# A change to a kernel

A Trainium2 kernel in raw Bass. Each change is traced through the code before it is run; then its result is given, and at the end why.

## The inputs

From the reference program:

~~~python
D_MODEL = 1024
BATCH = 1
SEQ = 256
DEPTH = 1
LRU_WIDTH = 512
LRU_BLOCKS = 8
LRU_BLOCK_DIM = LRU_WIDTH // LRU_BLOCKS
LRU_C = 8.0
CONV_WIDTH = 4
GDN_HEADS = 4
GDN_DK = 128
GDN_DV = 128
GDN_CHUNK = 64
SB_HEADS = 8
SB_DH = 64
SB_BLOCK = 128
GLA_HEADS = 4
GLA_DK = 128
GLA_DV = 128
GLA_GATE_RANK = 16
GLA_TAU = 16.0
GLA_CHUNK = 16
N_BRANCHES = 4
BRANCH_WIDTH = 512
N_EXPERTS = 16
N_GROUPS = 4
EXPERTS_PER_GROUP = N_EXPERTS // N_GROUPS
TOP_K = 2
D_EXPERT = 512
LN_EPS = 1e-5
NORM_EPS = 1e-6
DN_ALPHA = (2 * DEPTH) ** 0.25
DN_BETA = (8 * DEPTH) ** -0.25
IN_SPLITS = (
    LRU_WIDTH,
    3 * GDN_HEADS * GDN_DK,
    GDN_HEADS,
    GDN_HEADS,
    GDN_HEADS * GDN_DV,
    3 * SB_HEADS * SB_DH,
    GLA_HEADS * (2 * GLA_DK + GLA_DV),
    GLA_GATE_RANK,
    GLA_HEADS * GLA_DV,
    N_BRANCHES * D_MODEL,
)
D_IN = sum(IN_SPLITS)
_first_inputs = first_inputs
_narrow_inputs = first_inputs
DEPTH_2 = 2
N_MIXERS = 2
N_LAYERS_A = (DEPTH_2 + 1) // 2
def setup_inputs(seed=0):
    out = dict(first_inputs(seed))
    for name, value in second_inputs(seed + 1).items():
        if name != "x":
            out[name + "_2"] = value
    return out
def setup_inputs(seed=0):
    import zlib
    import numpy as np
    out = dict(_drawn_inputs(seed))
    spreads = {}
    factors = {'ada_b_2': 6.74,
     'pre_norm_2': 7.525,
     'post_norm_2': 8.0,
     'diff_lambda_2': 8.0,
     'diff_subln_2': 8.0}
    for name, (base, spread) in spreads.items():
        noise = np.random.default_rng([zlib.crc32(name.encode()), seed]).standard_normal(out[name].shape)
        drawn = base * np.exp(spread * noise) if base else spread * noise
        out[name] = __import__('jax').numpy.asarray(drawn.astype(out[name].dtype))
    for name, factor in factors.items():
        out[name] = (out[name] * factor).astype(out[name].dtype)
    return out
~~~

## The kernel

This version passes the check below. Parts that the changes do not touch are left out, as marked.

~~~python
import math
from collections import Counter
from contextlib import ExitStack
import numpy as np
import concourse.bass as bass
from concourse import mybir
F32 = mybir.dt.float32
I32 = mybir.dt.int32
F32R = mybir.dt.float32r
ALU = mybir.AluOpType
ACT = mybir.ActivationFunctionType
AX = mybir.AxisListType
S = 256
D = 1024
DT = D // 128
# ... lines 16 to 19 left out
SLOTS = 128 * TILES
RUNS = TILES * IN_GROUP
D_FF = 2752
A_IN, DIFF_IN = 1736, 3072
TOPK = 64
DN_ALPHA = 2 ** 0.25
LN_EPS, EPS = 1e-5, 1e-6
BIG = 1e30
LAM_INIT = 0.8 - 0.6 * math.exp(-0.3 * 1)
R = 6
UNIT = 2048
N_MOD = 9 * D
N_COLS = N_MOD // 128
# ... lines 33 to 42 stand in the diff
    0, 512, 2048, 2056, 2568, 4104, 5640, 5656, 6168)
V_CONV_A, V_CONV_AB, V_BA, V_BX, V_LAM, V_BGLA, V_NB, V_ND, V_SUB, V_CONV_B, V_C, V_LN_G, V_LN_B = (
    0, 16, 20, 24, 28, 32, 36, 37, 38, 40, 88, 96, 104)
BRANCH_ORDER = [0, 2, 3, 1]
PROJ_UNITS = {"a": 2, "b": 8, "c": 6, "d": 8}
STEPS = [("proj", w, u) for w in "abcd" for u in range(PROJ_UNITS[w])]
def _put(after, steps):
    k = STEPS.index(after) + 1
    STEPS[k:k] = steps
_put(("proj", "a", 1), [("cols",), ("small",), ("a_conv",)])
_put(("proj", "b", 3), [("angles",)])
_put(("proj", "b", 7), [("a_gates",)])
_put(("proj", "c", 0), [("a_mult",)])
# ... lines 56 to 58 left out
for n in reversed(range(EARLY_ADA)):
    _put([s for s in STEPS if s[0] == "proj"][2 + n * 17 // EARLY_ADA], [("ada", n)])
def _weave(steps, tiles):
    out, put = [], 0
    for n, s in enumerate(steps):
        out.append(s)
        while put < len(tiles) and put * len(steps) < (n + 1) * len(tiles):
            out.append(tiles[put])
            put += 1
    return out + tiles[put:]
_MERGE = [("merge", k) for k in range(4 * DT)]
_put(("proj", "d", 6), [("c_z", 0)])
STEPS.append(_MERGE[0])
for hp in range(4):
# ... lines 73 to 79 stand in the diff
STEPS += _weave([(s, lv, half) for lv in range(1, 6) for s in ("b_y", "b_xy") for half in range(2)]
                + [("b_uw",)] + [(s, c) for c in range(4) for s in ("b_w", "b_o")] + [("b_end",)],
                _MERGE[20:22])
STEPS += _MERGE[22:32]
def ada_source(A, layer, k):
    w = A["ada_w_2"][layer]
    if k < 32:
        return w[k % 8 * 128:k % 8 * 128 + 128, k // 8 * 2048:k // 8 * 2048 + 2048].rearrange("(t p) n -> p t n", p=128), 1, 2048
    return w[(k - 32) * 256:(k - 32) * 256 + 256, 8192:9216].rearrange("(t p) n -> p t n", p=128), 2, 1024
def expert_units():
    out = []
    for s in range(RUNS + 1):
        if s < RUNS:
# ... lines 93 to 96 left out
def weight_loads(A):
    out = []
    def cols(w, c0, n):
        for c in range(c0, c0 + n, 256):
            m = min(256, n)
            c = min(c, c0 + n - m)
            out.append((w[:, c:c + m].rearrange("(t p) n -> p t n", p=128), w.shape[0] // 128, m, 128))
    def rows(w, r0, n):
        m = max(n // 128, 1)
        p = min(n, 128)
        out.append((w[r0:r0 + n, :].rearrange("(t p) n -> p t n", p=p), m, w.shape[1], p))
    def square(w):
        for r in range(0, D, 256):
            rows(w, r, 256)
    w_in, w_branch = A["w_in"][0], A["w_branch"][0]
    for c, n in ((C_A, 512), (C_GDN, 1536), (C_GATE_B, 512), (C_SB, 1536), (C_GLA, 1536), (C_GATE_D, 512)):
        cols(w_in, c, n)
    projections, out = out, []
    ada_at = set()
    def ada(layer, n):
        ada_at.add(len(out))
        out.append((*ada_source(A, layer, ADA_ORDER[layer][n]), 128))
# ... lines 119 to 131 stand in the diff
    marks = {"moe": len(out), "ada": ada_at}
    out += expert_units()
    for layer in range(2):
        for half in range(2):
            if half:
                mix = "dsa" if layer == 0 else "diff"
# ... lines 138 to 144 stand in the diff
            g, u, d = (A["ffn_w_%s_2" % k][layer][half] for k in ("gate", "up", "down"))
            for c in range(0, D_FF, 256):
                c = min(c, D_FF - 256)
                cols(g, c, 256)
                cols(u, c, 256)
                rows(d, c, 256)
    return out, marks
class Line:
    def __init__(self, eng, sem, own):
        self.eng, self.sem, self.own = eng, sem, own
        self.sent, self.seen = Counter(), Counter()
    def done(self, ins, name=None):
        name = name or self.own
# ... lines 158 to 169 left out
def build(nc, A, out):
    ctx = ExitStack()
    sems = {}
    def sem(name):
        if name not in sems:
            sems[name] = ctx.enter_context(nc.semaphore("s_" + name))
        return sems[name]
# ... lines 177 to 181 left out
    expert_at = {u: moe + k for k, u in enumerate(expert_units())}
    split_runs = [(marks[l, h], 3 * FF_GROUPS) for l in range(2) for h in range(2)]
    attention_runs = [(marks["attention", 0], -(-A_IN // 256)), (marks["attention", 1], DIFF_IN // 256)]
    for n in range(len(loads)):
        if any(a <= n < a + k for a, k in [(moe, len(expert_at))] + split_runs + attention_runs):
            split_no[n] = len(split_no)
    for first in (split_runs[0][0], split_runs[2][0]):
        k = split_no[first]
        split_no[first + 3], split_no[first + 4], split_no[first + 2] = k + 2, k + 3, k + 4
    lo_at = {n: 2 * (k + 1) for n, k in split_no.items()}
    def lo_wait(eng, n, r=0, back=0):
        eng.wait_ge(sem("w_lo"), r * 12 + (lo_at[n] - back))
    def is_wide(n):
        return any(a <= n < a + k and (n - a) % 3 < 2 for a, k in split_runs)
    mod = nc.dram_tensor("modulation", (2, N_MOD), F32, kind="Internal").ap()
    mod_raw = nc.dram_tensor("modulation_raw", (2, N_MOD), F32, kind="Internal").ap()
    def raw_rows(layer, q):
# ... lines 199 to 205 stand in the diff
        w_lo = buf("w_lo", 128, R, UNIT, dt=F32R, ctx=m0)
        m0.close()
        ring = buf("ring", 128, R, UNIT)
        xs = buf("xs", 128, 2, D)
        xT = buf("xT", 128, DT, S)
        rowbc = buf("rowbc", 128, 4, D)
        ident = buf("ident", 128, 128)
        ones256 = buf("ones256", 128, S)
        ones = ones256[:, 0:128]
        lamb = buf("lamb", 128, S)
        wr = buf("wr", 128, DT, 16)
        router_bias = buf("router_bias", 128, 16)
        ada_row = buf("ada_row", 128, 512)
        cols = buf("cols", 128, 128)
# ... lines 220 to 235 left out
        wsm = buf("wsm", 128, DT, 24, ctx=m0)
# ... lines 237 to 298 left out
        x_hi = buf("x_hi", 128, DT, S, dt=F32R, ctx=m0)
        x_lo = buf("x_lo", 128, DT, S, dt=F32R, ctx=m0)
# ... lines 301 to 318 left out
        y_hi = buf("y_hi", 128, D, dt=F32R, ctx=m1)
        y_lo = buf("y_lo", 128, D, dt=F32R, ctx=m1)
# ... lines 321 to 334 left out
        proj = buf("proj", 128, 2, DIFF_IN, ctx=m2)
        h = buf("h", 128, 2, D, ctx=m2)
# ... lines 337 to 340 left out
        qiT = proj[:, 0, 2048:3072].rearrange("p (a b) -> p a b", b=S)
        score = h[:, 0, 0:256]
        rl = h[:, 0, 256:512]
        wk = h[:, 0, 512:1024].rearrange("p (a b) -> p a b", b=S)
        sq_o = h[:, :, :].rearrange("p a b -> p (a b)")
        acc = merged[:, :, :].rearrange("p (i t) s -> p i (t s)", i=2)
        run_silu = silu[:, :, :].rearrange("p a b -> p (a b)")
        run_h = hid[:, :, :].rearrange("p a b -> p (a b)")
        block = ctx.enter_context(nc.Block())
        AFTER = ((3, 4), (5,), (6, 7), (8,))
        LAST_AFTER = ((3,), (4,))
        FIRST_AFTER = ((3, 4), (5,)), ((3, 4), (2, 5))
# ... lines 353 to 359 stand in the diff
            return P[:, bank:bank + 2, :].rearrange("p a b -> p (a b)")
        def halves(bank0):
            return P[:, bank0:bank0 + 2, :].rearrange("p b (h s) -> p (b h) s", s=S)
        @block.sync
        def _(sp):
            sp.dma_start(xs[:, :, :], A["x"][0].rearrange("(i p) d -> p i d", p=128)).then_inc(sem("x_here"), 16)
            passed, after_unit = Counter(), []
            for n in range(len(loads)):
                if moe <= n < moe + len(expert_at):
                    name, run, half = loads[n]
                    done = {"w_gate": "gate_out", "w_up": "up_out", "w_down": "down_out"}[name]
                    used, now = ("half_used", passed["half_used"] + 1) if half == 0 else (done, run + 1)
                else:
                    used = "wide_used" if is_wide(n) else "ada_used" if n in marks["ada"] else "unit_used"
                    now = passed[used] + 1
                passed[used] = now
                after_unit.append((used, now))
# ... lines 377 to 380 left out
            for n, load in enumerate(loads):
# ... lines 382 to 397 left out
        def _(pool):
            g = Line(pool, sem, "pool")
            def select(ap, pattern, base, mult, op=ALU.is_ge, fill=0.0):
                g.done(pool.affine_select(out=ap, in_=ap, compare_op=op, fill=fill, base=base, pattern=pattern,
# ... lines 402 to 423 left out
            for c, name, n in ((V_CONV_AB, "conv_a_b", 4), (V_BA, "rg_b_a", 4), (V_BX, "rg_b_x", 4),
                               (V_LAM, "rg_lambda", 4), (V_BGLA, "gla_b_gate", 4), (V_NB, "gdn_norm_w", 1),
                               (V_ND, "gla_norm_w", 1), (V_SUB, "diff_subln_2", 1), (V_C, "c_2", 8), (V_LN_G, "ln1_g", 8), (V_LN_B, "ln1_b", 8)):
                tiles.append((c, A[name][0].rearrange("(t p) -> t p", p=128), n))
            for c, src, n in tiles:
                load(rowst[c:c + n, :], src, "rows_here")
            load(wsm[:, :, 0:8], A["w_in"][0][:, C_BETA:C_BETA + 8].rearrange("(t p) n -> p t n", p=128), "small_here")
            load(wsm[:, :, 8:24], A["w_in"][0][:, C_LR:C_LR + 16].rearrange("(t p) n -> p t n", p=128), "small_here")
# ... lines 432 to 437 left out
            for k, name in enumerate(("rg_w_a", "rg_w_x")):
# ... lines 439 to 456 left out
                b = 1 << lv
                v = masks[:, lv, :].rearrange("p (n two b) -> p n two b", two=2, b=b)[:, :, 1, :]
                g.done(pool.memset(v, 1.0))
                select(v, [[-2 * b, 64 // b], [0, b]], 0, 1)
                select(v, [[2 * b, 64 // b], [0, b]], b - 1, -1)
            g.done(pool.memset(small[:, 64:72], 1.0))
            for b in range(4):
                select(small[:, 64 + b:65 + b], [[0, 1]], -32 * b, 1)
                select(small[:, 64 + b:65 + b], [[0, 1]], 32 * b + 15, -1)
            g.done(pool.tensor_tensor(small[:, 64:66], small[:, 64:66], small[:, 66:68], ALU.add))
            g.done(pool.tensor_tensor(parity[:, 0:1], small[:, 64:65], small[:, 65:66], ALU.add))
            g.done(pool.tensor_scalar(parity[:, 1:2], parity[:, 0:1], -1.0, -1.0, ALU.add, ALU.mult))
# ... lines 469 to 478 stand in the diff
                pool.dma_start(mod[layer].rearrange("(p q) -> p q", q=128), modr[:, layer, :]).then_inc(sem("mod_stored"), 16)
# ... lines 480 to 485 stand in the diff
            pool.wait_ge(sem("mixed"), 1)
            g.done(pool.iota(iota_i[:, :], [[1, SLOTS]], 0, channel_multiplier=0))
            g.done(pool.tensor_copy(slot_no[:, :], iota_i[:, :]))
            g.done(pool.iota(iota_i[:, 0:TILES], [[128, TILES]], 0, channel_multiplier=1))
            g.done(pool.tensor_copy(own_no[:, :], iota_i[:, 0:TILES]))
            g.mark("masks")
            for k in range(EARLY, ADA_QUADS):
                store_quad(0, k)
            load_modr(0)
            load(adab[:, :, :], A["ada_b_2"].rearrange("l (p q) -> p l q", q=128), "modr_here")
            store_mod(0)
            def mod_row(layer, k):
                return mod[layer][k * D:k * D + D]
# ... lines 499 to 503 left out
                    pool.wait_ge(sem("route_psum"), 1)
                load(pre_scale, mod_row(layer, 3 * sub + 1).partition_broadcast(128), "pre_here")
                load(pre_rows[:, 1, :], A["pre_norm_2"][layer][sub].partition_broadcast(128), "pre_here")
                g.see("pre_scaled")
                load(pre_shift, mod_row(layer, 3 * sub).partition_broadcast(1), "shift_here")
            load_pre(0)
            for n in range(6):
                layer, sub = n // 3, n % 3
                g.see("post_free")
                load(rowbc[:, 0, :], A["post_norm_2"][layer][sub].partition_broadcast(128), "post_here")
                load(rowbc[:, 1, :], mod_row(layer, 3 * sub + 2).partition_broadcast(128), "post_here")
                if n == 2:
                    store_mod(1)
# ... lines 517 to 523 stand in the diff
        def _(pe):
            t = Line(pe, sem, "pe")
            unit = [0]
            def take(ahead=0):
                n = unit[0]
                unit[0] += 1
                pe.wait_ge(sem("unit%d" % (n % R)), 16 * (n // R + 1))
                return ring[:, n % R, :]
            def mm(o, l, r, start=True, stop=True, **kw):
                return pe.matmul(o, l, r, start=start, stop=stop, **kw)
            def mm3(o, l, r, start, stop):
                mm(o, l[0], r[0], start, False)
                mm(o, l[0], r[1], False, False)
# ... lines 537 to 565 left out
            def square_out(lhs, name, turn_first):
# ... lines 567 to 571 left out
                for u in range(2):
                    w = take().rearrange("p (m n) -> p m n", n=D)
# ... lines 574 to 577 left out
                last = [take().rearrange("p (m n) -> p m n", n=D) for _ in range(2)]
# ... lines 579 to 588 left out
            def tile_cm(w, c, n=128):
# ... lines 590 to 592 left out
                for d in range(DT):
                    x = mm(P[:, k % 2, 0:S], w[:, d, c:c + 128], xT[:, d, :], start=d == 0, stop=d == DT - 1)
                t.tell(x, "proj")
                return x
            def tiles_tm(w, n=256):
                for i in range(2):
# ... lines 599 to 601 left out
                    for d in range(DT):
                        x = mm(P[:, k % 2, 0:n], xT[:, d, i * 128:i * 128 + 128], w[:, d, :],
                               start=d == 0, stop=d == DT - 1)
# ... lines 605 to 617 left out
            def p_small():
                pe.wait_ge(sem("small_here"), 64)
                for i in range(2):
                    for d in range(DT):
                        mm(P[:, 2, 8 * i:8 * i + 8], xT[:, d, i * 128:i * 128 + 128], wsm[:, d, 0:8],
                           start=d == 0, stop=d == DT - 1)
                for d in range(DT):
                    x = mm(P[0:16, 3, 0:S], wsm[:, d, 8:24], xT[:, d, :], start=d == 0, stop=d == DT - 1)
                t.tell(x, "small_psum")
            def p_proj(which, u):
                if which in "cd" and u in (4, 5):
# ... lines 629 to 640 left out
            def p_b_norm():
                t.see("squares")
                pe.wait_ge(sem("ada_out"), EARLY)
# ... lines 644 to 646 left out
            def p_c_z(hp):
                if hp == 0:
                    t.see("a_done")
                    pe.wait_ge(sem("b_rs"), 1)
                    pe.wait_ge(sem("proj_out"), 2 * sum(PROJ_UNITS[w] for w in "abc"))
# ... lines 652 to 667 left out
                    pe.wait_ge(sem("y2"), hp)
                for s in range(2):
                    r = slice(64 * s, 64 * s + 64)
                    c = (2 * hp + s) * 64
                    mm(P[r, 6, 0:S], sb_v[:, 0, c:c + 64], c_w[:, hp % 2, s, 0:S])
                    x = mm(P[r, 6, 128:S], sb_v[:, 1, c:c + 64], c_w[:, hp % 2, s, S:384], start=False,
                           skip_group_check=True)
                t.tell(x, "c_o")
            def p_d_gate():
                pe.wait_ge(sem("wup_here"), 16)
                for c in range(4):
                    x = mm(P[:, 2 + c // 2, (c % 2) * S:(c % 2) * S + S], wup[:, c * 128:c * 128 + 128], lrT[:, :])
                t.tell(x, "d_psum")
# ... lines 681 to 686 stand in the diff
                        x = mm(P[:, 4 + i, hh * 128:hh * 128 + 128], gl_k[:, hh, r], gl_q[:, hh, r])
                t.tell(x, "d_psum")
                for i in range(2):
                    for hh in range(4):
                        x = pe.transpose(P[:, 6 + i, hh * 128:hh * 128 + 128], d_kd[:, hh, i * 128:i * 128 + 128], ident[:, :])
                t.tell(x, "d_psum")
            def p_d_intra():
                t.see("d_am")
                for hh in range(4):
                    for i in range(2):
                        o = (hh % 2) * S + i * 128
                        mm(P[:, 4 + hh // 2, o:o + 128], gl_v[:, i, hh * 128:hh * 128 + 128], d_at[:, 4 * i + hh, :],
                           start=(hh % 2 == 0 and i == 0), skip_group_check=True)
# ... lines 700 to 804 left out
            def p_merge(k):
                n, d = BRANCH_ORDER[k // DT], k % DT
# ... lines 807 to 816 left out
                for c in range(DT):
                    mm(P[:, k % 2, 0:S], held["g"][:, c, (d % 2) * 128:(d % 2) * 128 + 128], xT[:, c, :],
                           start=c == 0, stop=c == DT - 1)
                for c in range(4):
                    x = mm(P[:, k % 2, S:2 * S], held["w"][:, c, (d % 4) * 128:(d % 4) * 128 + 128], yT[n][:, c, :],
                           start=c == 0, stop=c == 3)
                t.tell(x, "branch_psum")
            def p_ada(n, layer=0):
                unit_no = ADA_ORDER[layer][n]
                q = min(unit_no // 8, 4)
                k = QUADS[layer].index(q)
                d = unit_no % 8 if q < 4 else 2 * (unit_no - 32)
# ... lines 829 to 836 stand in the diff
                               w[:, dd, j * 512:j * 512 + 512], start=d + dd == 0, stop=d + dd == 7)
                t.tell(x, "ada_used")
            late_ada = [EARLY_ADA]
            def fill_ada(count):
                for _ in range(count):
                    p_ada(late_ada[0])
                    late_ada[0] += 1
            pe_steps = {"cols": p_cols, "small": p_small, "proj": p_proj, "a_gates": p_a_gates, "b_norm": p_b_norm,
                        "c_z": p_c_z, "c_cum": p_c_cum, "c_out": p_c_out, "d_gate": p_d_gate, "d_attn": p_d_attn,
                        "d_intra": p_d_intra, "d_chunk": p_d_chunk, "d_end": p_d_end, "b_rows": p_b_rows,
                        "b_kk": p_b_kk, "b_nat": p_b_nat, "b_y": p_b_y, "b_xy": p_b_xy, "b_uw": p_b_uw, "b_w": p_b_w,
                        "b_o": p_b_o, "b_end": p_b_end, "merge": p_merge, "ada": p_ada}
            def first_mixer():
# ... lines 850 to 852 left out
                for step, *which in STEPS:
                    if step in pe_steps:
                        pe_steps[step](*which)
                pe.wait_ge(sem("merged"), 4 * DT)
# ... lines 857 to 859 left out
            def one_tile(o, i, w, arriving=False):
                r = slice(i * 128, i * 128 + 128)
                for d in range(DT):
# ... lines 863 to 866 left out
                for d in range(DT):
                    if arriving and d % 4 == 0:
                        t.see("x_lo")
                    x = mm(o, x_lo[:, d, r], w[0][:, d, :], start=False, stop=d == DT - 1)
                return x
            def gate_up(f, w, gate, up, col, read):
                if read is not None:
                    pe.wait_ge(sem("hid"), read)
                for k, src in enumerate((gate, up)):
                    for d in range(DT):
                        x = mm3(P[0:w, f % 2, k * S:k * S + S], [part[:, d, col:col + w] for part in src],
                                (x_hi[:, d, :], x_lo[:, d, :]), start=d == 0, stop=d == DT - 1)
# ... lines 879 to 886 left out
            def unit_at(n0, j, r, wide=256):
                lo_wait(pe, n0 + j, r)
                return [w[:, (n0 + j) % R, 0:(DT * wide if wide != D else UNIT)].rearrange("p (m n) -> p m n", n=wide)
                        for w in (w_hi, w_lo)]
            def first_tiles(n, n0, h0):
                wide = unit_at(n0, 0, 0), unit_at(n0, 1, 0)
                rows = 2 * (h0 // 22)
                for i in range(2):
                    if h0:
                        pe.wait_ge(sem("hid"), h0 + i - 1)
                    for k, src in enumerate(wide):
# ... lines 898 to 910 left out
                wd = unit_at(n0, 2, 0, D)
                down(0, 128, wd, 0, h0 + 1, start=True, stop=False)
                down(1, 128, wd, 1, h0 + 2, start=False, stop=False).then_inc(sem("unit_used"), 1)
                down(2, 128, unit_at(n0, 5, 0, D), 0, h0 + 3, start=False, stop=False)
            def four_tiles(n0, r, h0):
                wide = [None, None]
                for f in range(4):
# ... lines 918 to 921 left out
                    if f == 0:
                        wd = unit_at(n0 - R, 5, r, D)
# ... lines 924 to 926 left out
                    wd = unit_at(n0, 3 * (g // 2) + 2, r, D)
# ... lines 928 to 930 left out
            def find_slots():
                pe.wait_ge(sem("wr_here"), 32)
                for i in range(2):
                    for d in range(DT):
                        x = mm(P[:, 3, 16 * i:16 * i + 16], xT[:, d, i * 128:i * 128 + 128], wr[:, d, :],
                               start=d == 0, stop=d == DT - 1)
# ... lines 937 to 945 left out
            def gather(k, part, bank):
                for c in range(4):
                    for i in range(2):
                        x = mm(P[:, bank, c * 128:c * 128 + 128], xs[:, i, 4 * part + c::DT], to_slot[:, i, k * 128:k * 128 + 128],
# ... lines 950 to 963 left out
            def wide_half(name, s, half, bank):
                w = expert_unit(name, s, half)
                r = slice(s // IN_GROUP % 2 * 128, s // IN_GROUP % 2 * 128 + 128)
                for m in range(4):
                    c = 4 * half + m
                    x = mm3(P[:, bank, :], (x_hi[:, c, r], x_lo[:, c, r]), [part[:, m, :] for part in w],
                            start=c == 0, stop=c == DT - 1)
# ... lines 971 to 995 left out
            def experts():
# ... lines 997 to 999 left out
                fill_ada(ADA_UNITS - late_ada[0])
                t.see("sorting")
                gather(0, 0, 7)
                gather(0, 1, 6)
                slot_columns()
                for s in range(RUNS + 1):
                    k, e = s // IN_GROUP, s % IN_GROUP
                    gathering = e == 2 and k + 1 < TILES
                    scattering = e == 1 and 0 < k
                    if s:
                        turn_hidden(s - 1)
                    if s < RUNS:
                        if e == 0:
                            pe.wait_ge(sem("x_sorted_lo"), 2 * k + 2)
# ... lines 1014 to 1020 stand in the diff
                            pe.wait_ge(sem("x_sorted_lo"), 2 * k + 2)
                            scatter(k - 1, 0, 7)
                        t.tell(wide_half("w_gate", s, 1, s % 2), "gate_out")
                        if scattering:
                            pe.wait_ge(sem("y_added"), 4 * (k - 1) + 1)
                            scatter(k - 1, 1, 7)
                        if gathering:
                            if k:
                                pe.wait_ge(sem("y_added"), 4 * k)
                            gather(k + 1, 0, 7)
                        t.tell(wide_half("w_up", s, 0, 2 + s % 2), "half_used")
                        if scattering:
# ... lines 1033 to 1052 left out
            def ffn(n):
# ... lines 1054 to 1061 left out
                held, last = unit_at(m - R, 5, 0, D), unit_at(m, 2, 0, D)
# ... lines 1063 to 1070 left out
            def turns(pieces):
                for k in range(0, len(pieces), 4):
# ... lines 1073 to 1076 left out
                    for m, src in enumerate(part):
                        x = pe.transpose(P[:, 2 + q % 2, m * 128:m * 128 + 128], src, ident[:, :])
                    t.tell(x, "turn")
            def project(sub, widths):
                for n, (u, i) in enumerate(project_order(len(widths))):
                    w, width = unit_at(unit[0] + u, 0, 0), widths[u]
                    k = t.sent["proj"]
                    pe.wait_ge(sem("proj_out"), k - 1)
                    t.tell(one_tile(P[:, k % 2, 0:width], i, [p[:, :, 256 - width:256] for p in w], arriving=u == 0), "proj")
                    if n == 0:
                        turn_normed(sub, 1)
                unit[0] += len(widths)
            def sparse(sub):
                project(sub, SPARSE_WIDTHS)
# ... lines 1091 to 1097 stand in the diff
                t.see("roped")
# ... lines 1099 to 1105 stand in the diff
                pe.wait_ge(sem("turned"), t.sent["turn"])
                n = 0
                for i in range(2):
                    kw = 128 * (i + 1)
                    for hh in range(8):
                        r = slice(64 * (hh % 2), 64 * (hh % 2) + 64)
                        if n >= 2:
                            pe.wait_ge(sem("idx_relu"), n - 1)
                        x = mm(P[:, n % 2, 0:kw], qiT[r, hh // 2, i * 128:i * 128 + 128], kT[r, 1, 0:kw])
                        t.tell(x, "idx")
# ... lines 1116 to 1122 stand in the diff
                    kw = 128 * (i + 1)
                    if n >= 1:
                        pe.wait_ge(sem("s_read"), n)
                    else:
                        pe.wait_ge(sem("idx_relu"), 16)
                    for k in range(4):
                        hh = 4 * hg + k
                        r = slice(64 * (hh % 2), 64 * (hh % 2) + 64)
                        x = mm(P[:, k % 2, (k // 2) * S:(k // 2) * S + kw], qT[r, hh // 2, i * 128:i * 128 + 128],
                               kT[r, 0, 0:kw])
                    t.tell(x, "s_psum")
                scores(0)
# ... lines 1135 to 1141 stand in the diff
                        if q >= 2:
                            pe.wait_ge(sem("pt_out"), q - 1)
                        for k in range(4):
                            x = pe.transpose(P[:, 2 + q % 2, k * 128:k * 128 + 128], pr[:, k, j * 128:j * 128 + 128], ident[:, :])
                        t.tell(x, "pt")
                    pe.wait_ge(sem("pt_out"), t.sent["pt"])
                    if n >= 2:
                        pe.wait_ge(sem("o_out"), n - 1)
                    for s in range(2):
                        for j in range(i + 1):
                            x = mm(P[64 * s:64 * s + 64, 4 + n % 2, 0:S], proj[:, j, 1088:1152], pT[:, j, 2 * s:2 * s + 2, :],
                                   start=j == 0, stop=j == i)
                    t.tell(x, "o_psum")
                pe.wait_ge(sem("o_out"), len(units))
                pe.wait_ge(sem("ada_out"), 2 * ADA_QUADS)
                square_out(lambda k, i: oT[:, k, i * 128:i * 128 + 128], "out", lambda: turn_normed(sub + 1, 0))
            dup2 = big[:, 0, :].rearrange("p (a b) -> p a b", b=128)
            def differential(sub):
                project(sub, [256] * (DIFF_IN // 256))
# ... lines 1161 to 1181 left out
                for n, (i, hg) in enumerate(units):
# ... lines 1183 to 1211 left out
            for n, kind in enumerate(SUBLAYERS):
                if n == 0 or SUBLAYERS[n - 1] == "ffn":
                    turn_normed(n, 0)
                {"ffn": ffn, "sparse": sparse, "differential": differential}[kind](n)
        @block.scalar
        def _(act):
# ... lines 1218 to 1223 left out
            def take_xT(sub=None):
                a.see("xt_psum1", 2)
                bank = 4 if sub else 6
                for c in range(4, 8):
# ... lines 1228 to 1232 left out
                    else:
                        f(dst, src, ACT.Identity, name, scale=cols[:, V_LN_G + c:V_LN_G + c + 1], bias=cols[:, V_LN_B + c:V_LN_B + c + 1])
# ... lines 1235 to 1246 left out
                a.see("proj")
                k = a.sent["proj_out"]
                f(dst, P[:, k % 2, 0:width], fn, "proj_out", scale=scale)
                if used is None:
                    used = k % 2
                if used:
                    a.mark("unit_used")
            def a_angles():
                a.see("sp_in")
                f(rope[:, :, :, :], rope[:, :, :, :], ACT.Sin)
            def a_cols():
                a.see("cols_ready")
# ... lines 1259 to 1269 stand in the diff
            def a_small():
                a.see("small_psum")
                f(small[:, 16:24].rearrange("p (i k) -> p i k", k=4), P[:, 2, 0:16].rearrange("p (i k) -> p i k", k=8)[:, :, 0:4],
                  ACT.Sigmoid, "beta")
                f(lrT[:, :], P[0:16, 3, 0:S], ACT.Copy)
                a.see("sp_in")
                f(small[:, 44:56], small[:, 44:56], ACT.Exp)
                f(small[:, 8:12], small[:, 4:8], ACT.Exp, "beta")
            def a_proj(which, u):
                if which == "a" and u == 0:
                    a.see("pads", 2)
                for c in (2 * u, 2 * u + 1):
                    if which == "a":
                        out_tile(a_pad[:, c, 3:S + 3])
                    elif which == "b" and c < 12:
                        out_tile(qkv_pad[:, c, 3:S + 3])
                    elif which == "b":
                        out_tile(gate_b[:, c - 12, :], ACT.Silu)
                    else:
                        q, k, v = (sb_q, sb_k, sb_v) if which == "c" else (gl_q, gl_k, gl_v)
                        if c < 4:
                            out_tile(q[:, c, :], scale=64 ** -0.5 if which == "c" else 128 ** -0.5)
                        elif c < 8:
                            out_tile(k[:, c - 4, :])
                        elif c < 12:
# ... lines 1295 to 1297 left out
            def a_a_gates():
                for g, (dst, bias) in enumerate(((a_r, V_BA), (a_i, V_BX))):
                    a.see("a_ri")
                    for c in range(4):
                        f(dst[:, c, :], P[:, 2 + 2 * g + c // 2, (c % 2) * S:(c % 2) * S + S], ACT.Sigmoid,
                          "a_act" if c == 3 else None, bias=cols[:, bias + c:bias + c + 1])
# ... lines 1304 to 1374 left out
            act_steps = {"a_mult": a_a_mult, "a_scan": a_a_scan, "angles": a_angles, "cols": a_cols,
                         "small": a_small, "proj": a_proj, "a_gates": a_a_gates, "b_conv": a_b_conv,
                         "b_norm": a_b_norm, "c_z": a_c_z, "c_cum": a_c_cum, "c_out": a_c_out, "d_gate": a_d_gate,
                         "d_end": a_d_end, "b_decay": a_b_decay, "b_nat": a_b_nat, "b_y": a_b_y, "b_uw": a_b_uw,
                         "b_end": a_b_end, "merge": a_merge, "ada": a_ada}
# ... lines 1380 to 1412 left out
            def a_experts():
# ... lines 1414 to 1417 left out
                ada_drain(0, EARLY)
# ... lines 1419 to 1423 left out
                ada_drain(0, EARLY + 1)
# ... lines 1425 to 1466 left out
            def row_squares(i):
                a.see("row")
                f(acc[:, i, :], xs[:, i, :], ACT.Square, accum_out=st[:, 8 + i:9 + i])
                f(st[:, 8 + i:9 + i], st[:, 8 + i:9 + i], ACT.Sqrt, "row_rs", scale=1 / D, bias=eps_ln[:, 1:2])
            def out_squares(i):
# ... lines 1472 to 1476 left out
                f(one, one, ACT.Identity, scale=1 / D, bias=eps_ln[:, 1:2])
                a.see("row")
                f(acc[:, i, 512:D], P[:, 5 + 2 * i, :], ACT.Square, accum_out=two)
                f(st[:, 16 + i:17 + i], two, ACT.Sqrt, "row_rs", scale=1 / D, bias=one)
            def turnover(n, kind):
# ... lines 1482 to 1487 left out
                if kind == "ffn":
# ... lines 1489 to 1494 left out
                if SUBLAYERS[n + 1] != "ffn":
                    project_out(n + 1, 0)
                columns(1)
            project_widths = {"sparse": SPARSE_WIDTHS, "differential": [256] * (DIFF_IN // 256)}
# ... lines 1499 to 1526 left out
            def a_project(sub):
                units = len(project_widths[SUBLAYERS[sub]])
                high(unit[0], (2,))
                for k in range(2 * units):
                    if k % 2 == 0 and k // 2 + 3 < units:
                        high(unit[0], (k // 2 + 3,))
                    if k:
                        project_out(sub, k)
            def a_sparse(n):
                a_project(n)
                table(ACT.Exp)
                for i in range(2):
                    r = slice(i * 128, i * 128 + 128)
# ... lines 1540 to 1547 stand in the diff
                    for hh in range(8):
                        a.see("idx")
                        if n >= 2:
                            act.wait_ge(sem("idx_add"), n - 1)
                        f(wk[:, n % 2, 0:kw], P[:, n % 2, 0:kw], ACT.Relu, "idx_relu")
                        n += 1
                ada_drain(1, 1)
                ada_drain(1, 2)
                for n in range(8):
                    i, hg = n // 4, n % 4
                    softmax_exps(n, i)
                    if n == 4:
                        ada_drain(1, 3)
# ... lines 1561 to 1566 left out
                ada_drain(1, 4)
                high(unit[0] + ATTENTION_UNITS["sparse"], range(3))
            def a_differential(n):
# ... lines 1570 to 1585 left out
                high(unit[0] + ATTENTION_UNITS["differential"], range(3))
            a.see("consts")
            take_xT()
            for step, *which in STEPS:
                if step in act_steps:
                    act_steps[step](*which)
            layer_norm_rs(2)
            a_experts()
            for n, kind in enumerate(SUBLAYERS):
                {"ffn": a_ffn, "sparse": a_sparse, "differential": a_differential}[kind](n)
                unit[0] += ATTENTION_UNITS[kind]
                turnover(n, kind)
        @block.vector
        def _(dve):
# ... lines 1600 to 1615 left out
            def take_xT(sub=None):
                v.see("xt_psum0", 2)
                bank = 2 if sub else 4
                for c in range(4):
# ... lines 1620 to 1624 left out
                    else:
                        ts(dst, src, cols[:, V_LN_G + c:V_LN_G + c + 1], cols[:, V_LN_B + c:V_LN_B + c + 1], ALU.mult, ALU.add, name)
# ... lines 1627 to 1634 left out
            def low(n0, js, r=0):
                for j in js:
                    n = n0 + j
                    if n in split_no:
                        slot, half = n % R, UNIT // 2
                        for q, c in enumerate((0, half)):
# ... lines 1641 to 1668 left out
            def v_cols():
                v.see("cols_psum")
                copy(cols[:, :], P[:, 7, 0:128], "cols_ready")
            def v_small():
                dve.wait_ge(sem("small_here"), 64)
                z, e, s, s2, q = (small[:, k:k + 12] for k in (32, 44, 72, 84, 96))
                ts(z[:, 0:4], cols[:, V_LAM:V_LAM + 4], -1.0)
# ... lines 1676 to 1693 left out
            def conv(dst, src, w0, stride, c, bias=None):
                tap = lambda w: cols[:, w0 + w * stride + c:w0 + w * stride + c + 1]
# ... lines 1696 to 1701 left out
            def v_a_conv():
                dve.wait_ge(sem("proj_out"), 4)
                for c in range(4):
                    conv(a_x[:, c, :], a_pad, V_CONV_A, 4, c, cols[:, V_CONV_AB + c:V_CONV_AB + c + 1])
# ... lines 1706 to 1746 left out
            def v_d_gate():
# ... lines 1748 to 1751 left out
                for c in range(4):
                    ts(d_y[:, c * S:c * S + S], P[:, 2 + c // 2, (c % 2) * S:(c % 2) * S + S],
                       cols[:, V_BGLA + c:V_BGLA + c + 1], -1.0, ALU.add, ALU.mult)
# ... lines 1755 to 1786 left out
            def branch_end(rs, bank, scale_col, gate, y, name):
                tt(rs, rs, P[:, bank:bank + 2, :].rearrange("p a b -> p (a b)"), ALU.mult)
                stt(y[:, :, :].rearrange("p a b -> p (a b)"), rs, cols[:, scale_col:scale_col + 1],
# ... lines 1790 to 1873 left out
            def v_merge(k):
                d = k % DT
# ... lines 1876 to 1879 left out
                if k < DT:
# ... lines 1881 to 1884 left out
            dve_steps = {"a_mult": v_a_mult, "a_scan": v_a_scan, "angles": rope_angles, "cols": v_cols,
                         "small": v_small, "a_conv": v_a_conv, "a_gates": v_a_gates, "b_conv": v_b_conv,
                         "b_norm": v_b_norm, "b_pre": v_b_pre, "c_z": v_c_z, "c_cum": v_c_cum, "d_gate": v_d_gate, "d_attn": v_d_attn,
                         "d_chunk": v_d_chunk, "d_end": v_d_end, "b_decay": v_b_decay,
                         "b_kk": v_b_kk, "b_nat": v_b_nat, "b_y": v_b_y, "b_xy": v_b_xy, "b_uw": v_b_uw,
                         "b_w": v_b_w, "b_o": v_b_o, "b_end": v_b_end, "merge": v_merge}
# ... lines 1891 to 1974 left out
            def low_at(n):
                for q, c in enumerate((0, UNIT // 2)):
# ... lines 1977 to 2082 left out
            def out_gain(n, kind):
                dve.wait_ge(sem("post_here"), 32 * (n + 1))
                stt(rowbc[:, 1, :], rowbc[:, 1, :], 0.5 if kind == "ffn" else 1.0, rowbc[:, 0, :], ALU.mult, ALU.mult)
            def out_rows(n, i):
                v.see("out")
                tt(h[:, i, 512:D], P[:, 5 + 2 * i, :], rowbc[:, 1, 512:D], ALU.mult, "row")
# ... lines 2089 to 2097 left out
            def turnover(n, kind):
# ... lines 2099 to 2105 left out
                if kind == "ffn":
# ... lines 2107 to 2114 left out
            def v_ffn(n):
# ... lines 2116 to 2127 left out
                out_gain(n, "ffn")
# ... lines 2129 to 2161 left out
            def v_sparse(n):
                low(unit[0], range(2, len(SPARSE_WIDTHS)))
                out_gain(n, "sparse")
# ... lines 2165 to 2216 left out
                low(unit[0] + ATTENTION_UNITS["sparse"], range(3))
# ... lines 2218 to 2220 left out
            def v_differential(n):
                low(unit[0], range(2, DIFF_IN // 256))
                out_gain(n, "differential")
# ... lines 2224 to 2248 left out
                ts(st[:, 59:60], cols[:, V_SUB:V_SUB + 1], 1.0 - LAM_INIT)
# ... lines 2250 to 2252 left out
                low(unit[0] + ATTENTION_UNITS["differential"], range(3))
            v.see("consts")
            take_xT()
            for step, *which in STEPS:
                if step in dve_steps:
                    dve_steps[step](*which)
# ... lines 2259 to 2268 left out
            for n, kind in enumerate(SUBLAYERS):
                {"ffn": v_ffn, "sparse": v_sparse, "differential": v_differential}[kind](n)
                unit[0] += ATTENTION_UNITS[kind]
                turnover(n, kind)
def kernel(**inputs):
# ... lines 2274 to 2281 left out
    out = nc.dram_tensor("out", (1, S, D), F32, kind="ExternalOutput").ap()
    build(nc, aps, out)
    return run_bass_kernel_spmd(nc, [arrays], core_ids=[0]).results[0]["out"]
~~~

## The check

Each version is built for the chip and then run in the instruction-level simulator with its race detector on. The run must end, and the outputs must be finite and agree with the reference within bounds. A version can fail by a data race, a semaphore race, a deadlock, NaN or inf, wrong values, a read of memory that it has not written, or a refusal by the build. The simulator fills memory that was never written with NaN and refuses most reads of bytes that still belong to an earlier tile.

## Change 1, to the kernel above

~~~diff
--- before.py
+++ after.py
@@ -33,10 +33,12 @@
 ADA_UNITS, ADA_QUADS = 36, 5
 QUAD_UNITS = [list(range(8 * q, 8 * q + 8)) if q < 4 else [32, 33, 34, 35] for q in range(ADA_QUADS)]
 QUADS = (2, 3, 4, 0, 1), (0, 1, 2, 3, 4)
-BANKS = (6, 7, 6, 0, 1), (6, 7, 6, 7, 6)
+BANKS = (6, 7, 6, 0, 1), (7, 7, 6, 7, 6)
 EARLY = 3
 ADA_ORDER = [[k for q in quads for k in QUAD_UNITS[q]] for quads in QUADS]
 EARLY_ADA = sum(len(QUAD_UNITS[q]) for q in QUADS[0][:EARLY])
+NEXT_ADA = len(QUAD_UNITS[QUADS[1][0]])
+DRAINS = [(0, k) for k in range(EARLY)] + [(1, 0)] + [(0, k) for k in range(EARLY, ADA_QUADS)] + [(1, k) for k in range(1, ADA_QUADS)]
 FF_GROUPS = (D_FF + 255) // 256
 FF_DONE = 256 * FF_GROUPS - D_FF
 C_A, C_GDN, C_BETA, C_GATE_B, C_SB, C_GLA, C_LR, C_GATE_D, C_MERGE = (
@@ -73,7 +75,8 @@
     if hp < 3:
         STEPS.append(("c_z", hp + 1))
     STEPS += [("c_cum", hp)] + _MERGE[2 * hp + 1:min(2 * hp + 3, 8)] + [("c_out", hp)]
-STEPS += [("d_gate",), ("b_pre",), _MERGE[8], _MERGE[9], ("d_attn",), _MERGE[10], ("d_intra",)]
+STEPS += [("d_gate",), ("b_pre",)] + [("ada", n, 1) for n in range(NEXT_ADA)]
+STEPS += [_MERGE[8], _MERGE[9], ("d_attn",), _MERGE[10], ("d_intra",)]
 STEPS += _weave([("d_chunk", c) for c in range(16)], _MERGE[11:14])
 STEPS += [("d_end",), _MERGE[14], _MERGE[15], ("b_rows",), ("b_decay",), _MERGE[16], _MERGE[17], ("b_kk",), _MERGE[18],
           ("b_nat",), _MERGE[19]]
@@ -119,13 +122,14 @@
     for step, *which in STEPS:
         if step == "proj":
             out.append(projections.pop(0))
+        elif step == "merge":
+            b, d = BRANCH_ORDER[which[0] // DT], which[0] % DT
+            if d % 4 == 0:
+                out.append((w_branch[b][:, d * 128:d * 128 + 512].rearrange("(t p) n -> p t n", p=128), 4, 512, 128))
+            if d % 2 == 0:
+                cols(w_in, C_MERGE + b * D + d * 128, 256)
         elif step == "ada":
-            ada(0, which[0])
-    for b in BRANCH_ORDER:
-        for half in range(2):
-            out.append((w_branch[b][:, half * 512:half * 512 + 512].rearrange("(t p) n -> p t n", p=128),
-                        4, 512, 128))
-            cols(w_in, C_MERGE + b * D + half * 512, 512)
+            ada(which[1] if len(which) > 1 else 0, which[0])
     square(A["w_out"][0])
     for n in range(EARLY_ADA, ADA_UNITS):
         ada(0, n)
@@ -138,7 +142,7 @@
                 marks["attention", layer] = len(out)
                 cols(A[mix + "_w_in_2"][0], 0, A_IN if layer == 0 else DIFF_IN)
                 if layer == 0:
-                    for n in range(ADA_UNITS):
+                    for n in range(NEXT_ADA, ADA_UNITS):
                         ada(1, n)
                 square(A[mix + "_w_out_2"][0])
             marks[layer, half] = len(out)
@@ -199,7 +203,7 @@
         n = 4 if q < 4 else 2
         return mod_raw[layer][q * 2048:q * 2048 + n * 512].rearrange("(j n) -> j n", n=512), 32 * n
     def quad_ends(layer, k):
-        return ADA_UNITS * layer + sum(len(QUAD_UNITS[q]) for q in QUADS[layer][:k + 1])
+        return sum(len(QUAD_UNITS[QUADS[l][j]]) for l, j in DRAINS[:DRAINS.index((layer, k)) + 1])
     with ctx:
         merged = buf("merged", 128, DT, S)
         m0 = ExitStack()
@@ -353,7 +357,7 @@
         SUBLAYERS = ("ffn", "sparse", "ffn", "ffn", "differential", "ffn")
         LATE_DOWN = 0, 3
         SPARSE_WIDTHS = [256] * (A_IN // 256) + [A_IN % 256]
-        ATTENTION_UNITS = {"sparse": -(-A_IN // 256) + ADA_UNITS + D // 256, "differential": DIFF_IN // 256 + D // 256, "ffn": 0}
+        ATTENTION_UNITS = {"sparse": -(-A_IN // 256) + ADA_UNITS - NEXT_ADA + D // 256, "differential": DIFF_IN // 256 + D // 256, "ffn": 0}
         def project_order(units):
             return [(0, 0), (1, 0), (0, 1), (1, 1)] + [(u, i) for u in range(2, units) for i in range(2)]
         def two_banks(bank):
@@ -469,10 +473,10 @@
             g.mark("masks")
             def store_quad(layer, k):
                 rows, p = raw_rows(layer, QUADS[layer][k])
-                pool.wait_ge(sem("ada_out"), ADA_QUADS * layer + k + 1)
+                pool.wait_ge(sem("ada_out"), DRAINS.index((layer, k)) + 1)
                 pool.dma_start(rows, ada_row[0:p:32, :]).then_inc(sem("ada_stored"), 16)
             def load_modr(layer):
-                pool.wait_ge(sem("ada_stored"), 16 * ADA_QUADS * (layer + 1))
+                pool.wait_ge(sem("ada_stored"), 16 * (1 + DRAINS.index((layer, ADA_QUADS - 1))))
                 load(modr[:, layer, :], mod_raw[layer].rearrange("(p q) -> p q", q=128), "modr_here")
             def store_mod(layer):
                 g.see("modr")
@@ -480,6 +484,7 @@
                 pool.wait_ge(sem("mod_stored"), 16 * (layer + 1))
             for k in range(EARLY):
                 store_quad(0, k)
+            store_quad(1, 0)
             pool.wait_ge(sem("b_read"), 1)
             for k, name in enumerate(("ln1_g", "ln1_b", "ln2_g", "ln2_b")):
                 load(rowbc[:, k, :], A[name][0].partition_broadcast(128), "ln_here")
@@ -517,7 +522,7 @@
                 if n < 5:
                     load_pre(n + 1)
                 if n == 1:
-                    for k in range(ADA_QUADS):
+                    for k in range(1, ADA_QUADS):
                         store_quad(1, k)
                     load_modr(1)
         @block.tensor
@@ -681,6 +686,7 @@
             def p_d_attn():
                 t.see("d_q")
                 pe.wait_ge(sem("y2"), 4)
+                pe.wait_ge(sem("ada_out"), DRAINS.index((1, 0)) + 1)
                 for i in range(2):
                     for hh in range(4):
                         r = slice(i * 128, i * 128 + 128)
@@ -829,8 +835,10 @@
                 w = take().rearrange("p (m n) -> p m n", n=2048 if q < 4 else 1024)
                 if n == 0 and layer == 0:
                     t.see("cond")
-                if d == 0 and k >= 2:
-                    pe.wait_ge(sem("ada_out"), ADA_QUADS * layer + k - 1)
+                if d == 0:
+                    earlier = [m for m, (l, j) in enumerate(DRAINS[:DRAINS.index((layer, k))]) if BANKS[l][j] == BANKS[layer][k]]
+                    if earlier:
+                        pe.wait_ge(sem("ada_out"), earlier[-1] + 1)
                 for dd in range(w.shape[1]):
                     for j in range(w.shape[2] // 512):
                         x = mm(P[32 * j:32 * j + 1, BANKS[layer][k], :], cols[:, V_C + d + dd:V_C + d + dd + 1],
@@ -1014,7 +1022,7 @@
                         if s >= 2:
                             pe.wait_ge(sem("run_h"), s - 1)
                         else:
-                            pe.wait_ge(sem("ada_out"), EARLY + s + 1)
+                            pe.wait_ge(sem("ada_out"), DRAINS.index((0, EARLY + s)) + 1)
                         t.tell(wide_half("w_gate", s, 0, s % 2), "half_used")
                         if scattering:
                             pe.wait_ge(sem("y_split"), k)
@@ -1091,7 +1099,7 @@
                 filled = [0]
                 def fill(count):
                     for _ in range(count):
-                        k = filled[0]
+                        k = NEXT_ADA + filled[0]
                         filled[0] += 1
                         p_ada(k, 1)
                 fill(3)
@@ -1099,7 +1107,7 @@
                 for i in range(2):
                     turns([proj[:, i, 128 * k:128 * k + 128] for k in range(8)])
                     turns([proj[:, i, 1152 + 128 * k:1280 + 128 * k] for k in range(4)])
-                fill(5)
+                fill(3)
                 t.see("dup")
                 for i in range(2):
                     turns([dup[:, i, :], dup2[:, i, :]])
@@ -1116,7 +1124,7 @@
                         if n % 2:
                             fill(1)
                         n += 1
-                fill(8)
+                fill(6)
                 units = [(i, hg) for i in range(2) for hg in range(4)]
                 def scores(n):
                     i, hg = units[n]
@@ -1135,7 +1143,7 @@
                 for n, (i, hg) in enumerate(units):
                     if n + 1 < len(units):
                         scores(n + 1)
-                    fill((2, 2, 2, 2, 1, 1, 1, 1)[n])
+                    fill(1)
                     t.see("p_ready")
                     for j in range(i + 1):
                         q = t.sent["pt"]
@@ -1259,11 +1267,16 @@
                 f(cols[:, V_C:V_C + 8], cols[:, V_C:V_C + 8], ACT.Silu, "cond")
             def ada_drain(layer, k):
                 act.wait_ge(sem("ada_used"), quad_ends(layer, k))
-                if layer + k:
-                    act.wait_ge(sem("ada_stored"), 16 * (ADA_QUADS * layer + k))
+                before = DRAINS.index((layer, k))
+                if before:
+                    act.wait_ge(sem("ada_stored"), 16 * before)
                 p = 128 if QUADS[layer][k] < 4 else 64
                 f(ada_row[0:p, :], P[0:p, BANKS[layer][k], :], ACT.Copy, "ada_out")
-            def a_ada(n):
+            def a_ada(n, layer=0):
+                if layer:
+                    if n + 1 == NEXT_ADA:
+                        ada_drain(1, 0)
+                    return
                 for k in range(EARLY):
                     if n + 1 == quad_ends(0, k):
                         ada_drain(0, k)
@@ -1540,8 +1553,6 @@
                     turned([qT[:, 0:4, r], qT[:, 4:8, r], qiT[:, 0:4, r]])
                 for i in range(2):
                     turned([kT[:, 0:2, i * 128:i * 128 + 128]])
-                    if i == 1:
-                        ada_drain(1, 0)
                 n = 0
                 for i in range(2):
                     kw = 128 * (i + 1)
~~~

### Trace

1. Hunks in order.
- Constants: `BANKS[1][0]` goes from 6 to 7; `NEXT_ADA` and `DRAINS` are new.
- `STEPS`: eight `("ada", n, 1)` steps go in after `d_gate`/`b_pre`.
- `weight_loads`: merge loads move into the `STEPS` walk; layer 1 ada loads split into 8 and 28.
- `quad_ends`: now a sum over `DRAINS`. `ATTENTION_UNITS["sparse"]`: 8 fewer.
- Pool: `store_quad`, `load_modr` thresholds on `ada_out` and `ada_stored`; `store_quad(1, 0)` moves early.
- PE: `p_d_attn` waits `ada_out`; `p_ada` has a new bank guard; the expert wait and the `fill` counts change.
- ACT: `ada_drain`, `a_ada`; the old `ada_drain(1, 0)` is removed.

2. Constants. `QUADS[1][0]` is 0, so `NEXT_ADA` = 8. `EARLY_ADA` = 8+8+4 = 20. `DRAINS` is (0,0),(0,1),(0,2),(1,0),(0,3),(0,4),(1,1),(1,2),(1,3),(1,4). `quad_ends` gives 8, 16, 20, 28, 36, 44, 52, 60, 68, 72. The first three match what `a_ada` compares for layer 0, so those drains are unchanged.

3. Load order against take order. Do the loads follow PE order? All `proj` and early `ada` steps stand before `_MERGE[0]`; that makes 24+20 = 44 units. Merges are appended in rising order: 0; 1,2; 3,4; 5,6; 7; then 8 and on. Per half the new loop emits the branch unit at d=0, gate columns at d=0 and at d=2: the old order w, g, g, with the same column starts (`d * 128` = 0, 256, 512, 768). Units 44 to 49 serve branch 0, 50 to 57 are layer 1 ada, 58 on serve the next branch. The insertion falls between merges 7 and 8, a branch boundary, so no held unit spans it. After the mixer come `w_out`, layer 0 units 20 to 35 through `fill_ada`, and later layer 1 units 8 to 35.

4. Ring release. `after_unit` numbers ada units by `passed["ada_used"] + 1`, in load order; unit 50 gets 21. PE tells `ada_used` in the same order, so 21 arrives with that unit. Load 56 reuses slot 2 after 21. Merge marks and lines 377 to 380 are left out; all merges up to 7 precede the insertion on every engine, so nothing printed makes their release depend on a later step.

5. Indices after the move. The experts start 8 units later, so index 88 becomes 96 and the slot base goes from 4 to 0. Is a slot hard-wired? `unit_at` uses `(n0 + j) % R`, `take` uses `n % R`, `expert_at` and `split_no` derive from `marks`. The sparse run is 7+28+4 = 39 units, agreeing with `ATTENTION_UNITS`. After it the shift is back to zero. The allocation of `w_hi` is left out, so its overlay cannot be tested.

6. First new access: PE writes bank 7 in `p_ada(0, 1)`. `earlier` over the first three drains with bank 7 is [1], so it waits `ada_out` >= 2, already met. Is another reader of bank 7 still busy? Printed steps: merges use banks 0 and 1, `d_gate` 2 and 3, `c_o` bank 6. Bank 6 may still be read after `c_out`, since PE awaits `y2` 4 only after the inserted `ada` steps, as in `p_d_attn`; moving to bank 7 avoids that. `p_c_z` at hp 0 waits `b_rs`, after `b_norm`, which itself waited for the early drains. The `c_z` and `c_cum` operands are left out; no printed line puts them in bank 7.

7. Next user of bank 7: `p_d_attn` transposes into `P[:, 6 + i, ...]`. It now waits `ada_out` >= `DRAINS.index((1, 0)) + 1` = 4, so ACT's read of bank 7 is complete. The Trainium skill's PSUM page makes any two-engine overlap in one bank and quadrant an error; this wait closes it.

8. Does that wait cycle? ACT reaches `a_ada(7, 1)` after `a_d_gate` and waits `ada_used` >= 28. PE supplies it from eight steps before `d_attn`, needing only loads and `ada_out` 2. ACT also needs `ada_stored` >= 48, from stores of three quads drained in the projection phase. No cycle.

9. Operands of that drain. It reads partitions 0 to 127 of bank 7, while PE writes only rows 0, 32, 64 and 96. Are the other rows unwritten? `ada_drain(0, 1)` had already read the same full rectangle of bank 7, and the store takes only `ada_row[0:p:32]`. `cols[:, V_C...]` holds the silu since `cond`, seen at layer 0 unit 0; layer 1 reads it later than that.

10. Pool. `store_quad(1, 0)` waits `ada_out` 4 and stands before `b_read`. Could Pool be needed meanwhile? What follows is `ln_here` and then `mixed`; the printed PE and ACT path to drain 4 needs neither. `ada_row` is overwritten at (0,3) only after `ada_stored` >= 64, which includes this store. One store is in flight at a time, so a multiple of 16 cannot be met by a mixture. `load_modr(0)` waits 96, six stores; `load_modr(1)` waits 160, ten stores.

11. Experts. Layer 0 quads 3 and 4 use banks 0 and 1; `earlier` is empty and no guard is emitted. The old guards were `ada_out` 2 and 3, long met, so nothing is lost. Gate runs s=0 and s=1 wait 5 and 6, exactly the drains of banks 0 and 1.

12. Sparse fills: 3+3+8+6+8 = 28, units 8 to 35. The first fill now writes bank 7 instead of 6, with `ada_out` >= 4. Is the previous FFN's bank 7 read finished? `out_rows` and `out_squares` read `P[:, 5 + 2 * i, :]` to make the rows that `turn_normed(sub, 1)` transposes within `project`, ahead of the fill. It closes on that data chain.

13. Later quads. Quad (1,2), bank 6, waits 3; (1,3), bank 7, waits 7; (1,4), bank 6, waits 8. Fill 17 begins (1,3) inside `fill(6)`. ACT drains (1,1) after sixteen relus, needing 52 = eight fills, and (1,2), needing 60 = sixteen fills; PE has done both before blocking. The store of (1,1) needed by drain (1,2) comes from Pool's n == 1 block, the same block that had to supply a store for the old drain (1,1). At softmax n=4 drain (1,3) needs 68, i.e. fill 24, issued by PE at n=3 right after `scores(4)`. Fill 25 at n=4 needs drain 8, already past. Drain (1,4) needs fill 28 at n=7, and `square_out` waits 10 drains. No cycle.

14. Removed drain. The old `ada_drain(1, 0)` in the `turned` loop leaves no orphan: Pool's n == 1 loop starts at 1, and no printed wait expects that earlier `ada_out`.

15. Weighing. Counts, banks and load order agree. The riskiest access is PE's early write of bank 7, closed at its end by the new wait in `p_d_attn` and at its start by `b_rs` and the guard, as far as printed. The residual risk is in left-out bank users, merge release and slot overlays. The forecast is a pass.

Verdict before the run: it passes the check (chance of passing: 84 in 100).

### Result

The version passed the check. It also gave the right result on a Trainium2 chip.

## Why change 1 passed

A near version deadlocked:

~~~text
DeadlockException: Deadlock detected!
simulate(): machine quiescent with 7 timeline(s) still parked — deadlock:
  Core 0: PE waits for SP, SP waits for PE.
  The program has branches, so an instruction said to be still to come may never run.
  Core 0: PE is stuck at I-2115 (EventSemaphore, just before kernel.py:537): s_unit2 (Sem103) is 128 and must be >= 144. SP I-148 (DMACopy, kernel.py:394) would add 16, but SP is stuck at it; 58 more instructions would add to it.
[cut]
~~~

From that version to this one:

~~~diff
--- before.py
+++ after.py
@@ -123,11 +123,12 @@
         if step == "proj":
             out.append(projections.pop(0))
+        elif step == "merge":
+            b, d = BRANCH_ORDER[which[0] // DT], which[0] % DT
+            if d % 4 == 0:
+                out.append((w_branch[b][:, d * 128:d * 128 + 512].rearrange("(t p) n -> p t n", p=128), 4, 512, 128))
+            if d % 2 == 0:
+                cols(w_in, C_MERGE + b * D + d * 128, 256)
         elif step == "ada":
             ada(which[1] if len(which) > 1 else 0, which[0])
-    for b in BRANCH_ORDER:
-        for half in range(2):
-            out.append((w_branch[b][:, half * 512:half * 512 + 512].rearrange("(t p) n -> p t n", p=128),
-                        4, 512, 128))
-            cols(w_in, C_MERGE + b * D + half * 512, 512)
     square(A["w_out"][0])
     for n in range(EARLY_ADA, ADA_UNITS):
~~~

`take` names no tensor: `n = unit[0]` counts units, so load order must equal PE take order. The place most easily broken is the eight layer 1 ada units, which PE takes between merges 7 and 8. In the passing version `elif step == "merge":` appends merge loads inside the `STEPS` walk. Units 44 to 49 are then the first branch's merges and 50 to 57 ada.

The near version appended ada units during the walk and every merge after it, so 44 to 51 were ada and merges began at 52. PE's first eight merges still took 44 to 49, then `p_ada(0, 1)` took unit 50. That is slot 50 % 6 = 2, needing 16 * (50 // 6 + 1) = 144. The message has `s_unit2` at 128 and needing 144, and SP's I-148 would add the 16.

To refill slot 2, SP needs unit 44 released. `after_unit` records it as `ada_used` 21, which PE tells only after taking unit 50. The part of the message shown does not name SP's semaphore and the SP wait is left out, so this pair is likely; the 144 fits exactly. By the same count, the first eight merges in that version had already multiplied ada weights before the hang (its values were never compared).

The rule comes from the code; the message confirms the cycle.

The trace in hindsight. The forecast was right. Step 3 decided it: the inserted ada units are 50 to 57, on a branch boundary, in PE's order; step 4 added the matching release, `ada_used` 21. These are the numbers that the near version breaks. The recounts in steps 2, 5 and 10 to 13 hold: drain ends up to 72, 88 to 96, 39 units, 28 fills, waits of 96 and 160.

Steps 4, 5 and 6 rested partly on left-out lines: merge release, the `w_hi` overlay, and bank 7 in `p_c_z` and `c_cum`. Step 14 could test only printed waits. The simulator pass settles these doubts for the checker, and the separate chip run gave the right result.

To carry over. When a change inserts units into a stream that producer and consumer index only by count, list both orders around the insertion and check which semaphore releases each slot; a mismatch can hang one ring length later.
